# A change to a kernel

A Trainium2 kernel in raw Bass. Each change is traced through the code before it is run; then its result is given, and at the end why.

## The inputs

From the reference program:

~~~python
D_MODEL = 1024
BATCH = 1
SEQ = 128
DEPTH = 2
DEC_BATCH = 1
DEC_SEQ = 1024
PAST_LEN = 128
GRID_W = 64
N_MIXERS = 2
N_HYENA = (DEPTH + 1) // 2
N_SSD = DEPTH // 2
RMS_EPS = 1e-6
HY_SHORT_W = 3
HY_EMB = 33
HY_BANDS = (HY_EMB - 1) // 2
HY_HIDDEN = 64
HY_SHORT_DECAY_FRAC = 0.3
HY_LONG_DECAY_FRAC = 1.5
HY_DECAY_TARGET = 1e-2
HY_MAX_DECAY = math.log(HY_DECAY_TARGET) / HY_SHORT_DECAY_FRAC
HY_MIN_DECAY = math.log(HY_DECAY_TARGET) / HY_LONG_DECAY_FRAC
SSD_D_INNER = 2 * D_MODEL
SSD_HEAD_DIM = 64
SSD_HEADS = SSD_D_INNER // SSD_HEAD_DIM
SSD_GROUPS = 4
SSD_STATE = 128
SSD_CONV_W = 5
SSD_CHUNK = 128
SSD_XBC = SSD_D_INNER + 2 * SSD_GROUPS * SSD_STATE
SSD_IN = SSD_D_INNER + SSD_XBC + 2 * SSD_HEADS
N_EXPERTS = 16
EXPERT_FF = 1024
EC_FACTOR = 2
kernel_name = 'hybrid_hyena_ssd_expert_choice_dit_step'
~~~

The reference program's inputs, by name, type and shape:

~~~text
x_prompt: float32 [1, 128, 1024]
x_sample: float32 [1, 1024, 1024]
state_ssd: float32 [1, 1, 2, 32, 64, 128]
c: float32 [1, 1024]
c_ctx: float32 [1024]
norm_g: float32 [2, 2, 1024]
ada_w: float32 [2, 1024, 6144]
ada_b: float32 [2, 6144]
hy_in_w: float32 [1, 1024, 3072]
hy_in_b: float32 [1, 3072]
hy_short_w: float32 [1, 3, 3072]
hy_short_b: float32 [1, 3072]
hy_f_w1: float32 [1, 33, 64]
hy_f_b1: float32 [1, 64]
hy_f_w2: float32 [1, 64, 64]
hy_f_b2: float32 [1, 64]
hy_f_w3: float32 [1, 64, 2048]
hy_f_freq: float32 [1, 64]
hy_f_bias: float32 [1, 1024]
hy_out_w: float32 [1, 1024, 1024]
ssd_in_w: float32 [1, 1024, 5184]
ssd_conv_w: float32 [1, 5, 3072]
ssd_conv_b: float32 [1, 3072]
ssd_dt_bias: float32 [1, 2, 32]
ssd_A_log: float32 [1, 2, 32]
ssd_D: float32 [1, 32]
ssd_norm_g: float32 [1, 2048]
ssd_out_w: float32 [1, 2048, 1024]
moe_router: float32 [2, 1024, 16]
moe_w_gate: float32 [2, 16, 1024, 1024]
moe_w_up: float32 [2, 16, 1024, 1024]
moe_w_down: float32 [2, 16, 1024, 1024]
final_norm_g: float32 [1024]
~~~

## The kernel

This version passes the check below. Parts that the changes do not touch are left out, as marked.

~~~python
from contextlib import ExitStack
import numpy as np
import concourse.bass as bass
from concourse import mybir
F32 = mybir.dt.float32
F32R = mybir.dt.float32r
U32 = mybir.dt.uint32
ALU = mybir.AluOpType
ACT = mybir.ActivationFunctionType
AX = mybir.AxisListType
P = 128
D = 1024
KD = D // P
TILES = 9
# ... lines 15 to 23 left out
HEADS = 32
HEAD = 64
INNER = 2 * D
GROUPS = 4
XBC_TILES = 24
# ... lines 29 to 47 left out
    def __init__(self, eng, sem, base=0):
        self.eng, self.sem, self.base, self.n = eng, sem, base, 0
# ... lines 50 to 55 left out
class Mem:
# ... lines 57 to 62 left out
    def sb(self, name, shape, dt=F32):
        return self.ctx.enter_context(self.nc.sbuf_tensor(self.prefix + name, shape, dt))
    def psum(self, name="banks"):
        return self.ctx.enter_context(self.nc.psum_tensor(self.prefix + name, [P, 8, HALF], F32))
    def sem(self, name):
        sem = self.nc.alloc_semaphore(name=self.prefix + name)
        self.sems.append(sem)
        return sem
# ... lines 71 to 108 left out
def phase_front(nc, io, keep):
    mod = keep["modulation"]
    rows = mod.rows
    with ExitStack() as ctx:
        m = Mem(nc, ctx, "front_")
        RING = 3
# ... lines 115 to 170 left out
        with nc.Block() as block:
# ... lines 172 to 202 left out
            def _(act):
# ... lines 204 to 216 left out
                def tile_evict(t):
# ... lines 218 to 222 left out
                    for k in range(0, ACT_K):
                        gain, shift = args(t, k)
                        act.activation(hf[:, t % HF, k, :], turned_x(k),
                                       ACT.Identity, bias=shift, scale=gain).then_inc(s_ea, 1)
                def tile_lead(t):
# ... lines 228 to 231 left out
                    act.activation(h_hi[:, :, t * P:(t + 1) * P], hf[:, t % HF, :, :], ACT.Copy).then_inc(s_hi, 1)
# ... lines 233 to 243 left out
                for t in range(TILES + 2):
# ... lines 245 to 250 left out
                    if t in WEIGHTS_BEHIND:
                        q = t - WEIGHTS_BEHIND[0]
                        act.wait_ge(keep["s_hy_w"][q], 16)
                        act.activation(split[:, q, 0, :, :], w[:, q, :, :], ACT.Copy).then_inc(s_wh, 1)
# ... lines 255 to 295 left out
            def _(dve):
# ... lines 297 to 326 left out
                def tile_rest(t):
                    dve.wait_ge(s_hi, t + 1)
                    dve.tensor_tensor(h_lo[:, :, t * P:(t + 1) * P], hf[:, t % HF, :, :],
                                      h_hi[:, :, t * P:(t + 1) * P].bitcast(F32), ALU.subtract).then_inc(s_lo, 1)
# ... lines 331 to 349 left out
                for t in range(TILES + 3):
# ... lines 351 to 358 left out
                    if t - 1 in WEIGHTS_BEHIND:
                        q = t - 1 - WEIGHTS_BEHIND[0]
                        dve.wait_ge(s_wh, q + 1)
                        dve.tensor_tensor(split[:, q, 1, :, :], w[:, q, :, :], split[:, q, 0, :, :].bitcast(F32),
                                          ALU.subtract).then_inc(s_wl, 1)
# ... lines 364 to 372 left out
def phase_norm(nc, io, keep, layer):
    x_rows = io["x_dram"].rearrange("(t p) d -> t p d", p=P)
    with ExitStack() as ctx:
        m = Mem(nc, ctx, f"norm{layer}_")
        RING = 4
# ... lines 378 to 405 left out
        with nc.Block() as block:
# ... lines 407 to 416 left out
            def _(act):
# ... lines 418 to 428 left out
                def tile_evict(t):
# ... lines 430 to 432 left out
                    for k in range(0, 4):
                        gain, shift = args(t, k)
                        act.activation(hf[:, t % HF, k, :], pb[:, 6 + k // 4, (k % 4) * P:(k % 4 + 1) * P],
                                       ACT.Identity, bias=shift, scale=gain).then_inc(s_ea, 1)
                def tile_lead(t):
                    act.wait_ge(s_ea, 4 * t + 4)
                    act.wait_ge(s_ed, 4 * t + 4)
                    act.activation(h_hi[:, :, t * P:(t + 1) * P], hf[:, t % HF, :, :], ACT.Copy).then_inc(s_hi, 1)
# ... lines 441 to 443 left out
                for t in range(TILES + 2):
# ... lines 445 to 450 left out
                    if t == DT_SPLIT_AT:
                        act.wait_ge(keep["s_ssd_wdt"], 48)
                        act.activation(dt_split[:, 0, :, :], wdt[:, :, :], ACT.Copy).then_inc(s_dts, 1)
                    if t == SPLIT_AT:
                        act.wait_ge(keep["s_ssd_w"][0], 16)
                        act.activation(split[:, 0, 0, :, :], w[:, 0, :, :], ACT.Copy).then_inc(s_wh, 1)
# ... lines 457 to 481 left out
            def _(dve):
# ... lines 483 to 498 left out
                def tile_rest(t):
                    dve.wait_ge(s_hi, t + 1)
                    dve.tensor_tensor(h_lo[:, :, t * P:(t + 1) * P], hf[:, t % HF, :, :],
                                      h_hi[:, :, t * P:(t + 1) * P].bitcast(F32), ALU.subtract).then_inc(s_lo, 1)
                for t in range(TILES + 3):
# ... lines 504 to 513 left out
                    if t == SPLIT_AT + 1:
                        dve.wait_ge(s_wh, 1)
                        dve.tensor_tensor(split[:, 0, 1, :, :], w[:, 0, :, :], split[:, 0, 0, :, :].bitcast(F32),
                                          ALU.subtract).then_inc(s_wl, 1)
# ... lines 518 to 522 left out
def phase_hyena_in(nc, io, keep):
    mod = keep["modulation"]
    rows = mod.rows
    with ExitStack() as ctx:
# ... lines 527 to 572 left out
        with nc.Block() as block:
# ... lines 574 to 639 left out
            def _(act):
                def evict(q):
# ... lines 642 to 650 left out
                    bias = prm[:, 2, 72 + part * 8 + blk:73 + part * 8 + blk]
                    act.activation(pad[:, pd, 1:1 + CTX_ROWS], pb[:, bank(q), 0:CTX_ROWS], ACT.Identity, bias=bias)
                    act.activation(pad[:, pd, LAT_AT + 1:THIRD + 3], pb[:, bank(q), CTX_ROWS:THIRD], ACT.Identity, bias=bias)
                    act.activation(pad[:, pd, THIRD + 3:GAPPED + 1].rearrange("p (a c) -> p a c", c=THIRD),
                                   pb[:, bank(q) + 1:bank(q) + 3, 0:THIRD], ACT.Identity, bias=bias).then_inc(s_ev, 1)
                    act.wait_ge(s_ev, q + 1)
                    act.activation(mid[:, pd, :], pad[:, pd, 1:1 + GAPPED], ACT.Identity,
                                   bias=prm[:, 2, 96 + part * 8 + blk:97 + part * 8 + blk],
                                   scale=prm[:, 2, 24 + part * 8 + blk:25 + part * 8 + blk]).then_inc(s_mid, 1)
                def lead(q):
# ... lines 661 to 664 left out
                    act.activation(split[:, q % 2, 0, :, :], w[:, q % 3, :, :], ACT.Copy).then_inc(s_hi, 1)
                def evict_u(blk, gos):
                    b = blk % 2
                    for go in gos:
# ... lines 669 to 672 left out
                        act.activation(u_rows[:, b, tiles[0]:tiles[1], :],
                                       pb[:, 6 + go % 2, 0:(tiles[1] - tiles[0]) * P].rearrange("p (a c) -> p a c", c=P),
                                       ACT.Copy).then_inc(s_ur, 1)
# ... lines 676 to 688 left out
            def _(dve):
                def rest(q):
                    dve.wait_ge(s_hi, q + 1)
                    dve.tensor_tensor(split[:, q % 2, 1, :, :], w[:, q % 3, :, :],
                                      split[:, q % 2, 0, :, :].bitcast(F32), ALU.subtract).then_inc(s_lo, 1)
# ... lines 694 to 758 left out
class Filter:
    PIECES = 3
    WIDTH = FOLD // PIECES
    def __init__(self, nc, m, io, filt, prm, columns, later, mod):
        self.io, self.filt, self.col = io, filt, columns
        self.bias, self.freq = [prm[:, 3, F_ROW + n:F_ROW + n + 1] for n in range(2)], prm[:, 3, F_ROW + 2:F_ROW + 3]
        with ExitStack() as until_lead:
            self.z, arg, turns = [until_lead.enter_context(nc.sbuf_tensor("filter_" + name, shape, F32)) for name, shape in
# ... lines 767 to 806 left out
    def first_angle(self, dve, pb, layer):
        ch = Chain(dve, self.s_dve)
        arg, col = self.arg[layer], self.col
# ... lines 810 to 815 left out
        dve.tensor_scalar(arg[:, :].rearrange("p (a c) -> p a c", c=self.WIDTH), pb[:, 0:self.PIECES, 0:self.WIDTH],
                          self.freq, col[:, layer:1 + layer], ALU.mult, ALU.add).then_inc(self.s_first, 1)
# ... lines 818 to 859 left out
def phase_long_conv(nc, io, keep):
    with ExitStack() as ctx:
        m = Mem(nc, ctx, "conv_")
        with ExitStack() as rounded:
            rates, win_r, ut_r, taps_r, z_r, kf_ctx_r = [
                rounded.enter_context(nc.sbuf_tensor("conv_rounded_" + name, shape, F32R)) for name, shape in CONV_TILES]
# ... lines 866 to 915 left out
        with nc.Block() as block:
# ... lines 917 to 1033 left out
            def _(act):
                act.wait_ge(s_negt, 16)
                with act.Fori(0, 2) as h:
                    act.wait_ge(s_half, h * 64 + 64)
                    for n in range(TAP_TILES):
# ... lines 1039 to 1041 left out
                        act.activation(win[:, n % 2, :], delta, ACT.Exp, scale=negt[:, tt:tt + 1]).then_inc(s_win, 1)
                        if n == 5:
                            act.activation(kf_ctx_r[:, :, :], taps[:, 16:18, :], ACT.Copy).then_inc(s_zh, 1)
                    def lead_filter(n):
                        act.wait_ge(s_zk, h * 8 + (n + 1))
                        act.activation(kf_r[:, n, :, :], z[:, n, :, :], ACT.Copy).then_inc(s_zh, 1)
                    def keep_filter(at):
                        act.wait_ge(s_kd, h * BLOCKS + (at + (2 if ORDER[at] in (2, 4, 6) else 1)))
                        act.activation(kf(ORDER[at]), pb[:, 2 * (at % 3):2 * (at % 3) + 2, :], ACT.Copy).then_inc(s_ke, 1)
                    def lead_input(i):
                        n = INPUT_SUMS[i]
                        act.wait_ge(s_zu, h * 8 + (i + 1))
                        act.activation(lead_in[n], ut[:, 7:9, :] if n == 3 else z[:, n, :, :], ACT.Copy).then_inc(s_zh, 1)
# ... lines 1055 to 1069 left out
                    act.activation(win_r[:, 0, :], ut[:, 0, :], ACT.Copy).then_inc(s_zh, 1)
# ... lines 1071 to 1078 left out
                    for ct in range(CT_HALF):
# ... lines 1080 to 1085 left out
                        act.activation(v[:, 3 * HALF:4 * HALF], pb[:, 6, :], ACT.Copy).then_inc(s_ve, 1)
            @block.vector
            def _(dve):
                tt_ = dve.tensor_tensor
                with dve.Fori(0, 2) as h:
# ... lines 1091 to 1101 left out
                    def rest(out, src, lead, ready):
                        dve.wait_ge(s_zh, h * 18 + ready)
                        tt_(out, src, lead.bitcast(F32), ALU.subtract).then_inc(s_zl, 1)
# ... lines 1105 to 1128 left out
                    tt_(zz(1), a, b, ALU.subtract).then_inc(s_zk, 1)
                    rest_filter(0)
                    rest_filter(1)
                    tt_(zz(2), zz(4), zz(6), ALU.subtract).then_inc(s_zk, 1)
                    tt_(zz(3), zz(7), zz(5), ALU.subtract).then_inc(s_zk, 1)
# ... lines 1134 to 1144 left out
                    stt(zz(5), q(4), -SQ, q(2), ALU.mult, ALU.subtract).then_inc(s_zk, 1)
# ... lines 1146 to 1162 left out
                    tt_(zz(2), x(0), x(2), ALU.subtract).then_inc(s_zu, 1)
                    tt_(x(3), x(3), x(1), ALU.subtract).then_inc(s_zu, 1)
                    tt_(zz(0), a, b, ALU.add).then_inc(s_zu, 1)
                    tt_(zz(1), a, b, ALU.subtract).then_inc(s_zu, 1)
# ... lines 1167 to 1171 left out
                    stt(zz(5), b, -SQ, x(2), ALU.mult, ALU.subtract).then_inc(s_zu, 1)
# ... lines 1173 to 1236 left out
            def _(pool):
                for h in range(2):
                    if h:
                        pool.wait_ge(s_iv, h * CT_HALF)
                    for a, b in zip(FWD_PIECES, FWD_PIECES[1:]):
                        pool.dma_start(rates[:, a:b], io["fwd"][:, a:b]).then_inc(s_fwd, 16)
class Router:
    COLS = 32
    BATCHES = ((0, 5), (5, TILES))
    def __init__(self, m, io, keep, layer, pb, turn_bank, part_bank, small_bank):
# ... lines 1247 to 1279 left out
        self.s_ex = m.sem("exp_ready")
# ... lines 1281 to 1307 left out
    def keep_turned(self, act, t):
# ... lines 1309 to 1311 left out
        act.activation(self.ht[:, :, :].rearrange("p (a k) c -> p a (k c)", a=2), self.turned, ACT.Copy).then_inc(self.s_ht, 1)
    def keep_parts(self, act, t):
# ... lines 1314 to 1316 left out
        act.activation(self.parts[:, :], self.part, ACT.Copy).then_inc(self.s_pk, 1)
    def exps(self, act, n):
        a, b = self.BATCHES[n]
        act.wait_ge(self.s_sh, n + 1)
        act.activation(self.ex[:, a:b, :], self.lg[:, a:b, :], ACT.Exp).then_inc(self.s_ex, 1)
# ... lines 1322 to 1379 left out
    def shift(self, dve, ch, n):
# ... lines 1381 to 1383 left out
        dve.tensor_tensor(self.lg[:, a:b, :], self.lg[:, a:b, :], self.top[:, 0, a:b].unsqueeze(2).broadcast_to([P, b - a, EXPERTS]),
                          ALU.subtract).then_inc(self.s_sh, 1)
    def soft(self, dve, ch, n):
        a, b = self.BATCHES[n]
        dve.wait_ge(self.s_ex, n + 1)
# ... lines 1389 to 1396 left out
def phase_hyena_out(nc, io, keep):
    x_rows = io["x_dram"].rearrange("(t p) d -> t p d", p=P)
    with ExitStack() as ctx:
# ... lines 1400 to 1431 left out
        with nc.Block() as block:
# ... lines 1433 to 1464 left out
            def _(act):
                def lead(t):
# ... lines 1467 to 1470 left out
                    act.activation(g_parts[:, t % 2, 0, :, :], g[:, t % G_RING, :, :], ACT.Copy).then_inc(s_hi, 1)
                for half in range(2):
                    act.wait_ge(s_w[half], 16)
                    for piece in range(W_PIECES):
                        ks, cols = weight_piece(half, piece)
                        act.activation(w_parts[:, 0, ks, cols], w[:, ks, cols], ACT.Copy).then_inc(s_hi, 1)
# ... lines 1477 to 1533 left out
            def _(dve):
# ... lines 1535 to 1541 left out
                def rest(t):
                    dve.wait_ge(s_hi, lead_count(t))
                    dve.tensor_tensor(g_parts[:, t % 2, 1, :, :], g[:, t % G_RING, :, :],
                                      g_parts[:, t % 2, 0, :, :].bitcast(F32), ALU.subtract).then_inc(s_lo, 1)
# ... lines 1546 to 1670 left out
def phase_route(nc, io, keep, layer):
    x_rows = io["x_dram"].rearrange("(t p) d -> t p d", p=P)
    h_rows = io["h_dram"].rearrange("(t p) d -> t p d", p=P)
    with ExitStack() as ctx:
# ... lines 1675 to 1712 left out
        s_ex = m.sem("exp_ready")
# ... lines 1714 to 1716 left out
        with nc.Block() as block:
# ... lines 1718 to 1746 left out
            def _(act):
# ... lines 1748 to 1755 left out
                def turned(t):
# ... lines 1757 to 1759 left out
                    act.activation(ht[:, t % 2, :, :].rearrange("p (a k) c -> p a (k c)", a=2),
                                   pb[:, 2 * (t % 2):2 * (t % 2) + 2, :], ACT.Copy).then_inc(s_ht, 1)
                def keep_parts(t):
# ... lines 1763 to 1765 left out
                    act.activation(parts[:, t % 2, :], pb[:, PART_BANK + t % 2, 0:P], ACT.Copy).then_inc(s_pe, 1)
                def exps(n):
                    a, b = BATCHES[n]
                    act.wait_ge(s_sh, n + 1)
                    act.activation(ex[:, a:b, :], lg[:, a:b, :], ACT.Exp).then_inc(s_ex, 1)
# ... lines 1771 to 1832 left out
            def _(dve):
# ... lines 1834 to 1853 left out
                def shift(n):
# ... lines 1855 to 1857 left out
                    dve.tensor_tensor(lg[:, a:b, :], lg[:, a:b, :], top[:, 0, a:b].unsqueeze(2).broadcast_to([P, b - a, EXPERTS]),
                                      ALU.subtract).then_inc(s_sh, 1)
                def soft(n):
                    a, b = BATCHES[n]
                    dve.wait_ge(s_ex, n + 1)
# ... lines 1863 to 1889 left out
def phase_experts(nc, io, keep, layer):
    with ExitStack() as ctx:
# ... lines 1892 to 1924 left out
        with nc.Block() as block:
# ... lines 1926 to 1965 left out
            def _(pe):
# ... lines 1967 to 1975 left out
                with pe.Fori(0, EXPERTS) as e:
                    pe.wait_ge(s_xt, e * 3 + 3)
                    for f in range(KD):
                        half, col = f // 4, (f % 4) * P
# ... lines 1980 to 2011 left out
            def _(act):
                def keep_rows(e1):
# ... lines 2014 to 2016 left out
                    act.activation(xt[:, 4:8, 0:CAP_LAT], pb[:, 5, :].rearrange("p (a c) -> p a c", c=P), ACT.Copy
                                   ).then_inc(s_xt, 1)
                    act.activation(xt[:, :, CAP_LAT:SLOTS], pb[:, 6, 0:P].rearrange("p (a c) -> p a c", c=CAP_CTX), ACT.Copy
                                   ).then_inc(s_xt, 1)
                def lead(e, half, part):
# ... lines 2022 to 2024 left out
                    act.activation(wd[:, half, 0, ks, :], ring[:, 4 + half, ks, :], ACT.Copy).then_inc(s_wh, 1)
                def hidden(e, f):
                    act.wait_ge(s_hid, e * 16 + (2 * f + 1))
                    act.activation(hid_parts[:, 0, f, :], hid[:, f % 2, :], ACT.Copy).then_inc(s_hh, 1)
# ... lines 2029 to 2042 left out
            def _(dve):
                def rest(e, half, part):
                    dve.wait_ge(s_wh, e * 4 + (2 * half + part + 1))
                    ks = slice(4 * part, 4 * part + 4)
                    dve.tensor_tensor(wd[:, half, 1, ks, :], ring[:, 4 + half, ks, :], wd[:, half, 0, ks, :].bitcast(F32),
                                      ALU.subtract).then_inc(s_wl, 1)
# ... lines 2049 to 2051 left out
                with dve.Fori(0, EXPERTS) as e:
                    for f in range(KD):
# ... lines 2054 to 2060 left out
                        dve.tensor_tensor(hid_parts[:, 1, f, :], hid[:, f % 2, :], hid_parts[:, 0, f, :].bitcast(F32),
                                          ALU.subtract).then_inc(s_hl, 1)
# ... lines 2063 to 2088 left out
R_DT, R_DA, R_CUM, R_W, R_TOT = range(5)
# ... lines 2090 to 2100 left out
def xbc_tile_of(q):
# ... lines 2102 to 2104 left out
    if g == GROUPS:
        return Z_TILES + 2 * GROUPS - 1
# ... lines 2107 to 2110 left out
    if g == GROUPS - 1 and j >= 6:
        return Z_TILES + GROUPS + j - 6
# ... lines 2113 to 2132 left out
GW = INNER // GROUPS
GH = HEADS // GROUPS
def per_head(ap):
    return ap.unsqueeze(2).broadcast_to([P, ap.shape[-1], HEAD])
def by_head(ap):
    return ap.rearrange("p (h c) -> p h c", c=HEAD)
FWD, BWD = 0, 1
U_TURN, U_LAST, U_DECAY, U_ROWS, U_GROUP, GROUP_UNITS = 0, 2, 3, 9, 12, 33
U_B, U_X, U_INIT, U_STEP = 0, (3, 7, 11, 14), (6, 10), 17
def phase_ssd_in(nc, io, keep):
    with ExitStack() as ctx:
# ... lines 2144 to 2150 left out
        eend = m.sb("decay_end", [P, TILES, 2 * HEADS])
# ... lines 2152 to 2175 left out
        s_side = [m.sem(f"side_bank_emptied{b}") for b in range(2)]
# ... lines 2177 to 2182 left out
        prm, rates, tri, ident = keep["prm"], keep["rates"], keep["tri"], keep["ident"]
# ... lines 2184 to 2187 left out
        def S(n):
            return work[0:2 * HEADS, n * TOK:(n + 1) * TOK]
        def bank(q):
            return 3 * (q % 2)
        def side(u):
            return pb[:, 6 + u % 2, :]
        def wait_empty(eng, u):
            if u >= 2:
                eng.wait_ge(s_side[u % 2], u // 2)
        def wait_taken(eng, u):
            eng.wait_ge(s_side[u % 2], u // 2 + 1)
# ... lines 2199 to 2202 left out
        def chunk_of(s, d):
            if s == CTX_SLOT:
                return 0
            return 1 + s if d == FWD else 8 - s
# ... lines 2207 to 2210 left out
        def wait_out_free(act, q):
            if q >= 2:
                act.wait_ge(s_st[q % 2], STORED_BEFORE[q])
            if q >= 2 + LEAD_IN:
                g, j = place(q - 2)
                if j == 0 and g < GROUPS:
# ... lines 2217 to 2219 left out
        with nc.Block() as block:
            @block.sync
            def _(sp):
# ... lines 2223 to 2230 left out
                def keep_init(g, d):
                    wait_taken(sp, unit(g, U_INIT[d]))
                    sp.dma_start(io["s_dram"][1 if d == FWD else 8, :, g, d, :], state[:, d, 0, :]).then_inc(s_kept[d][0], 16)
# ... lines 2234 to 2237 left out
                def keep_step(g, i):
                    for d in range(2):
                        wait_taken(sp, step_unit(g, i, d))
                        sp.dma_start(io["s_dram"][2 + i if d == FWD else 7 - i, :, g, d, :], state[:, d, (i + 1) % 2, :]
# ... lines 2242 to 2255 left out
                for q in range(TILES_IN):
                    if q >= LEAD_IN:
# ... lines 2258 to 2260 left out
                        if j == 5 and g + 1 < GROUPS:
# ... lines 2262 to 2271 left out
                for d in range(2):
                    for b in range(2):
                        sp.wait_ge(s_kept[d][b], 64 * GROUPS)
                sp.wait_ge(s_xs, 16 * GROUPS)
                sp.wait_ge(s_out, 64 * GROUPS)
            @block.tensor
            def _(pe):
# ... lines 2279 to 2288 left out
                def turn_rates(which):
                    for t in range(LAST_TILE):
                        ins = pe.transpose(side(U_TURN + which)[:, t * 64:(t + 1) * 64], S(which)[:, t * P:(t + 1) * P],
                                           ident[0:64, 0:64])
                    ins.then_inc(s_unit, 1)
                def turn_last():
                    wait_empty(pe, U_LAST)
                    for which in range(2):
                        ins = pe.transpose(side(U_LAST)[:, which * 64:(which + 1) * 64], S(which)[:, LAST_TILE * P:TOK],
                                           ident[0:64, 0:64])
                    ins.then_inc(s_unit, 1)
                def cumulate(n):
                    left, back = ((TRI_LE, 0), (TRI_GE, 1), (TRI_GT, 0), (TRI_LT, 1), (None, 0), (None, 1))[n]
                    wait_empty(pe, U_DECAY + n)
                    pe.matmul(side(U_DECAY + n)[:, 0:TILES * HEADS], ones[:, :] if left is None else tri[:, left, :],
                              rates[:, :, R_DA, back * HEADS:(back + 1) * HEADS], start=True, stop=True).then_inc(s_unit, 1)
                def cumulate_rows(n):
                    wait_empty(pe, U_ROWS + n)
                    for t in range(*ROW_PARTS[n]):
                        for back, right in ((0, TRI_LE), (1, TRI_GE)):
                            ins = pe.matmul(pb[back * HEADS:(back + 1) * HEADS, 6 + (U_ROWS + n) % 2, (t % 4) * P:(t % 4 + 1) * P],
                                            rates[:, t, R_DA, back * HEADS:(back + 1) * HEADS], tri[:, right, :],
                                            start=True, stop=True)
                    ins.then_inc(s_unit, 1)
                def turn(q, u, part):
                    pe.wait_ge(s_si, XBC_BEFORE[q] + 1)
                    wait_empty(pe, u)
                    for n, c in enumerate(range(*PARTS[part])):
                        ins = pe.transpose(side(u)[:, n * P:(n + 1) * P], out[:, q % 2, columns(c)], ident)
                    ins.then_inc(s_unit, 1)
                def turn_init(g, d):
# ... lines 2320 to 2322 left out
                    for j in range(4):
                        ins = pe.transpose(side(u)[:, j * P:(j + 1) * P], init[:, d, j, :], ident)
                    ins.then_inc(s_unit, 1)
                def contribute(g, s):
# ... lines 2327 to 2329 left out
                    for d in range(2):
# ... lines 2331 to 2334 left out
                        if s == CTX_SLOT:
                            for j in range(4):
                                ins = pe.matmul(side(u)[:, j * P:(j + 1) * P], xw[:, d, j * P:(j + 1) * P], b_rows,
                                                start=True, stop=True)
                        else:
                            ins = pe.matmul(side(u), b_rows, xw[:, d, :], start=True, stop=True)
# ... lines 2341 to 2390 left out
                product3(pe, lambda piece: pb[0:2 * HEADS, 3 + piece, 0:THIRD], (dt_split[:, 0, :, :], dt_split[:, 1, :, :]),
# ... lines 2392 to 2400 left out
            def _(act):
                ch = Chain(act, s_act)
                def lead(q):
# ... lines 2404 to 2409 left out
                    act.activation(split[:, q % 2, 0, :, :], w[:, q % SSD_RING, :, :], ACT.Copy).then_inc(s_hi, 1)
# ... lines 2411 to 2415 left out
                def xbc_tile(q):
# ... lines 2417 to 2421 left out
                    act.activation(pad[:, b, 2:2 + CTX_ROWS], pb[:, bank(q), 0:CTX_ROWS], ACT.Copy)
                    act.activation(pad[:, b, LAT_AT + 2:THIRD + 4], pb[:, bank(q), CTX_ROWS:THIRD], ACT.Copy)
                    act.activation(pad[:, b, THIRD + 4:GAPPED + 2].rearrange("p (a c) -> p a c", c=THIRD),
                                   pb[:, bank(q) + 1:bank(q) + 3, 0:THIRD], ACT.Copy).then_inc(s_ev, 1)
# ... lines 2426 to 2428 left out
                    act.activation(mid[:, b, :], pad[:, b, 2:2 + GAPPED], ACT.Identity,
                                   bias=prm[:, 1, x:x + 1], scale=prm[:, 0, 2 * XBC_TILES + x:2 * XBC_TILES + x + 1]
# ... lines 2431 to 2433 left out
                    act.wait_ge(s_cv, n + 1)
                    wait_out_free(act, q)
                    act.activation(out[:, q % 2, :], mid[:, n % 2, :], ACT.Silu).then_inc(s_si, 1)
                def decays(n):
                    u = U_DECAY + n
                    slot, back = ((R_CUM, 0), (R_CUM, 1), (None, 0), (None, 1), (R_TOT, 0), (R_TOT, 1))[n]
# ... lines 2440 to 2447 stand in the diff
                    act.activation(S(2)[:, t0 * P:t1 * P], side(u)[0:2 * HEADS, 0:(t1 - t0) * P], ACT.Copy).then_inc(s_side[u % 2], 1)
                def b_rows(g, part):
                    u, (c0, c1) = unit(g, U_B + part), PARTS[part]
                    act.wait_ge(s_unit, u + 1)
                    act.activation(brow[:, c0:c1, :].rearrange("p t c -> p (t c)"), side(u)[:, 0:(c1 - c0) * P], ACT.Copy
                                   ).then_inc(s_side[u % 2], 1)
                def x_rows(g, j, part):
# ... lines 2455 to 2462 left out
                    act.activation(xrow[:, c0:c1, j * P:(j + 1) * P], side(u)[:, 0:(c1 - c0) * P].rearrange("p (t c) -> p t c", c=P),
                                   ACT.Copy).then_inc(s_side[u % 2], 1)
                def first_state(g, d):
# ... lines 2466 to 2470 left out
                    act.activation(state[:, d, 0, :], side(u), ACT.Copy).then_inc(s_side[u % 2], 1)
                def ctx_end(g):
                    for d in range(2):
# ... lines 2474 to 2477 left out
                        act.activation(ctx_state[:, d, :, :].rearrange("p a c -> p (a c)"), side(u), ACT.Copy
                                       ).then_inc(s_side[u % 2], 1)
# ... lines 2480 to 2514 left out
                ch.step(act.activation(hcol[:, 2:3], hcol[:, 1:2], ACT.Exp))
                act.wait_ge(s_dt, 1)
                act.activation(S(0).rearrange("p (a c) -> p a c", c=THIRD), pb[0:2 * HEADS, 3:6, 0:THIRD],
                               ACT.Identity, bias=hcol[:, 0:1]).then_inc(s_dv, 1)
                act.wait_ge(s_dv, 1)
                ch.link(act.activation(S(1), S(0), ACT.Abs))
                ch.link(act.activation(S(2), S(1), ACT.Exp, scale=-1.0))
# ... lines 2522 to 2535 left out
            def _(dve):
                ch = Chain(dve, s_dve)
                def rest(q):
# ... lines 2539 to 2541 left out
                    dve.tensor_tensor(split[:, q % 2, 1, :, :], w[:, q % SSD_RING, :, :], split[:, q % 2, 0, :, :].bitcast(F32),
                                      ALU.subtract).then_inc(s_lo, 1)
# ... lines 2544 to 2556 left out
                def keep_rates(which):
                    u = U_TURN + which
                    dve.wait_ge(s_unit, u + 1)
                    dve.tensor_copy(rates[:, 0:LAST_TILE, which, :], side(u).rearrange("p (a c) -> p a c", c=64)
                                    ).then_inc(s_side[u % 2], 1)
                def keep_last():
                    dve.wait_ge(s_unit, U_LAST + 1)
                    for which in range(2):
                        ins = dve.tensor_copy(rates[:, LAST_TILE, which, :], side(U_LAST)[:, which * 64:(which + 1) * 64])
                    ins.then_inc(s_side[U_LAST % 2], 1)
                def row_weights():
                    wait_taken(dve, U_DECAY + 2)
                    wait_taken(dve, U_DECAY + 3)
                    dve.tensor_tensor(rates[:, :, R_W, :], rates[:, :, R_DT, :], eend[:, :, :], ALU.mult).then_inc(s_rw, 1)
                def weigh(g, s, d):
# ... lines 2572 to 2578 left out
                    h0 = d * HEADS + g * GH
                    dve.tensor_tensor(by_head(xw[:, d, :]), by_head(xrow[:, c, :]), per_head(rates[:, c, R_W, h0:h0 + GH]), ALU.mult
                                      ).then_inc(s_xw, 1)
                def decay(g, i, d):
# ... lines 2583 to 2590 left out
                    h0 = d * HEADS + g * GH
                    dve.tensor_tensor(by_head(state[:, d, nxt, :]), by_head(state[:, d, now, :]),
                                      per_head(rates[:, c, R_TOT, h0:h0 + GH]), ALU.mult).then_inc(s_dec, 1)
                def add(g, i, d):
# ... lines 2595 to 2597 left out
                    dve.tensor_tensor(state[:, d, nxt, :], state[:, d, nxt, :], side(u), ALU.add).then_inc(s_side[u % 2], 1)
                def slot(g, s):
# ... lines 2600 to 2606 left out
                def middle(q):
# ... lines 2608 to 2614 left out
                    if j >= 6:
                        slot(g, 2 * (j - 6))
                    if j == 0:
                        slot(g - 1, 6)
                def end(q):
# ... lines 2620 to 2625 left out
                    if j >= 6:
                        slot(g, 2 * (j - 6) + 1)
# ... lines 2628 to 2676 left out
def phase_scan(nc, io, keep):
    x_rows = io["x_dram"].rearrange("(t p) d -> t p d", p=P)
    N = TILES * GROUPS
    RING = 3
    with ExitStack() as ctx:
        m = Mem(nc, ctx, "scan_")
        w = m.sb("w", [P, Z_TILES, D])
        cum = m.sb("cum", [P, RING, 2, GH, P])
        ec = m.sb("ec", [P, 2, 2 * GH, P])
# ... lines 2686 to 2690 left out
        cbm = m.sb("cbm", [P, 2, 2, P])
        yc = m.sb("yc", [P, RING, 4, P])
        sq = m.sb("sq", [P, GROUPS, GW])
# ... lines 2694 to 2701 left out
        s_w = [m.sem(f"w_in{g}") for g in range(GROUPS)]
        s_gate = m.sem("gate_in")
        s_cum = [m.sem(f"cum_in{b}") for b in range(RING)]
        s_in = [m.sem(f"group_in{b}") for b in range(RING)]
        s_x = [m.sem(f"x_in{b}") for b in range(2)]
        s_st = keep["s_scan_x_stored"]
        s_one = m.sem("ones_ready")
        s_gw = m.sem("w_scaled")
# ... lines 2710 to 2717 stand in the diff
        s_mix = m.sem("mix_ready")
        s_y = m.sem("y_done")
        s_yk = m.sem("y_kept")
        s_zg = m.sem("gated")
        s_sq = m.sem("squared")
        s_pj = m.sem("projected")
# ... lines 2724 to 2730 left out
        rates, ident, tri, prm = keep["rates"], keep["ident"], keep["tri"], keep["prm"]
# ... lines 2732 to 2737 left out
        def group_in(n):
            return sum(48 if k < GROUPS else 64 for k in range(n % RING, n + 1, RING))
        with nc.Block() as block:
            @block.sync
            def _(sp):
                def load(n):
                    t, g, r = n // GROUPS, n % GROUPS, n % RING
                    if n >= RING:
                        sp.wait_ge(s_zg, n - RING + 1)
                    src = bass.AP(io["row_dram"].tensor, (t * 2 * HEADS + g * GH) * P, [[0, P], [HEADS * P, 2], [1, GH * P]])
                    sp.dma_start(cum[:, r, :, :, :].rearrange("p d h l -> p d (h l)"), src).then_inc(s_cum[r], 16)
# ... lines 2749 to 2761 left out
                for n in range(N):
                    load(n)
                    if n < GROUPS:
# ... lines 2765 to 2777 left out
            def _(pe):
# ... lines 2779 to 2784 left out
                def project(n):
                    t, g = n // GROUPS, n % GROUPS
# ... lines 2787 to 2797 left out
                def y(n):
                    t, r, b = n // GROUPS, n % RING, n % 2
                    pe.wait_ge(s_mix, n + 1)
                    if t:
                        pe.wait_ge(s_ce, n - GROUPS + 1)
                    if n >= 2:
                        pe.wait_ge(s_yk, 4 * (n - 1))
                    kinds = [(xdt[:, b, d, :], cum[:, r, d, :, :]) for d in range(2)]
                    if t:
                        kinds = [(sg[:, r, d, :], ec[:, b, d * GH:(d + 1) * GH, :]) for d in range(2)] + kinds
# ... lines 2808 to 2832 left out
            def _(act):
                def start_decays(n):
                    r, b = n % RING, n % 2
                    act.wait_ge(s_cum[r], 16 * (n // RING + 1))
                    act.wait_ge(s_y, n - 1)
                    act.activation(ec[:, b, :, :], cum[:, r, :, :, :].rearrange("p d h l -> p (d h) l"), ACT.Exp).then_inc(s_e, 1)
                def decays(n):
                    t, g, r = n // GROUPS, n % GROUPS, n % RING
# ... lines 2841 to 2855 stand in the diff
                    if t:
                        act.wait_ge(s_red, t)
                    act.activation(sq[:, g, :], yc[:, n % RING, :, :].rearrange("p a l -> p (a l)"), ACT.Square).then_inc(s_sq, 1)
                def root(t):
                    act.wait_ge(s_ss, t + 1)
                    if t:
                        act.wait_ge(s_rcp, t)
                    act.activation(st[:, 0:1], pb[:, STATS_BANK, 0:1], ACT.Sqrt, bias=keep["eps"][:, 0:1], scale=1.0 / INNER
                                   ).then_inc(s_rt, 1)
                for n in range(N + 3):
                    if n < N:
                        decays(n)
                    if GROUPS <= n + 1 < N:
                        start_decays(n + 1)
                    if 1 <= n <= N:
                        square(n - 1)
                    if n >= 6 and n % 4 == 2:
# ... lines 2873 to 2888 stand in the diff
                    if n >= 2:
                        dve.wait_ge(s_y, n - 1)
                    x4 = by_head(xg[:, r, :]).unsqueeze(1).broadcast_to([P, 2, GH, HEAD])
                    dt4 = rates[:, t, R_DT, :].rearrange("p (d h) -> p d h", d=2)[:, :, g * GH:(g + 1) * GH].unsqueeze(3
                                                                                      ).broadcast_to([P, 2, GH, HEAD])
                    dve.tensor_tensor(xdt[:, b, :, :].rearrange("p d (h c) -> p d h c", c=HEAD), x4, dt4, ALU.mult).then_inc(s_xdt, 1)
                    if t:
                        dve.tensor_tensor(ec[:, b, :, :], ec[:, b, :, :], xbc[:, r, CT:CT + 1, :].broadcast_to([P, 2 * GH, P]),
                                          ALU.mult).then_inc(s_ce, 1)
                    dve.wait_ge(s_cb, n + 1)
                    dve.tensor_tensor(cbm[:, b, :, :], pb[:, CB_BANK, 0:P].unsqueeze(1).broadcast_to([P, 2, P]),
                                      tri[:, TRI_LE:TRI_GE + 1:2, :], ALU.mult).then_inc(s_cbm, 1)
                def gating(n):
                    t, g, r = n // GROUPS, n % GROUPS, n % RING
                    dve.wait_ge(s_y, n + 1)
                    if n >= RING:
                        dve.wait_ge(s_pj, n - RING + 1)
                        dve.wait_ge(s_sq, n - RING + 1)
                    for j in range(4):
                        k = 4 * g + j
                        dve.scalar_tensor_tensor(yc[:, r, j, :], xbc[:, r, j, :], keep["d_skip"][:, k:k + 1],
                                                 pb[:, y_bank(n), j * P:(j + 1) * P], ALU.mult, ALU.add).then_inc(s_yk, 1)
                    dve.wait_ge(s_yk, 4 * n + 4)
# ... lines 2912 to 2921 stand in the diff
                        dve.tensor_scalar(w[:, k, :], w[:, k, :], prm[:, 1, XBC_TILES + k:XBC_TILES + k + 1], None, ALU.mult
                                          ).then_inc(s_gw, 1)
                def residual(t):
                    dve.wait_ge(s_rt, t + 1)
                    dve.reciprocal(st[:, 1:2], st[:, 0:1]).then_inc(s_rcp, 1)
                    dve.wait_ge(s_rcp, t + 1)
                    dve.wait_ge(s_pj, 4 * t + 4)
# ... lines 2929 to 2942 left out
                    dve.tensor_tensor(part[:, 0, :], part[:, 0, :], part[:, 1, :], ALU.add).then_inc(s_add, 1)
                    dve.wait_ge(s_add, 3 * t + 2)
                    dve.tensor_tensor(part[:, 1, 0:2 * P], part[:, 0, 0:2 * P], part[:, 0, 2 * P:4 * P], ALU.add).then_inc(s_add, 1)
                    dve.wait_ge(s_add, 3 * t + 3)
                    if t:
                        dve.wait_ge(s_ss, t)
                    dve.tensor_tensor(red[:, :], part[:, 1, 0:P], part[:, 1, P:2 * P], ALU.add).then_inc(s_red, 1)
# ... lines 2950 to 2956 stand in the diff
                    if n < N:
                        mix(n)
                    if n < GROUPS:
                        scale_w(n)
                    if n >= 5 and n % 4 == 1:
                        sum_squares(n // 4 - 1)
                    if n >= 7 and n % 4 == 3:
                        residual(n // 4 - 1)
def phase_final(nc, io, keep):
    x_rows = io["x_dram"].rearrange("(t p) d -> t p d", p=P)
    with ExitStack() as ctx:
# ... lines 2968 to 2979 left out
        with nc.Block() as block:
            @block.sync
            def _(sp):
# ... lines 2983 to 2986 left out
                for t in range(TILES):
                    sp.wait_ge(s_y, t + 1)
                    dst = io["y_prompt"][0] if t == 0 else io["y_sample"][0, (t - 1) * P:t * P, :]
                    sp.dma_start(dst, x[:, t, :]).then_inc(s_out, 16)
                sp.wait_ge(s_out, 16 * TILES)
            @block.scalar
            def _(act):
                for t in range(TILES):
# ... lines 2995 to 2997 left out
                    act.activation(st[:, t, 1:2], st[:, t, 0:1], ACT.Sqrt, bias=keep["eps"][:, 0:1], scale=1.0 / D
# ... lines 2999 to 3008 left out
def build(nc, io):
    with ExitStack() as ctx:
        m = Mem(nc, ctx)
        tri = m.sb("tri", [P, 5, P])
        keep = {
# ... lines 3014 to 3021 left out
            "s_const": ctx.enter_context(nc.semaphore("const_in")),
# ... lines 3023 to 3039 left out
        with nc.sbuf_tensor("hyena_rounded_work", [P, KD * D], F32R) as rounded:
# ... lines 3041 to 3076 left out
        with ExitStack() as ssd:
            keep["rates"] = ssd.enter_context(nc.sbuf_tensor("rates", [P, TILES, 5, 2 * HEADS], F32))
            with ExitStack() as inner:
# ... lines 3080 to 3083 left out
                keep["ssd_wdt"] = early.sb("wdt", [P, KD, 2 * HEADS])
                keep["ssd_hcol"] = early.sb("head_columns", [2 * HEADS, 3])
# ... lines 3086 to 3088 left out
                keep["ssd_dt_split"] = early.sb("wdt_split", [P, 2, KD, 2 * HEADS], F32R)
# ... lines 3090 to 3153 left out
OUTPUTS = {"y_prompt": (1, CTX_ROWS, D), "y_sample": (1, LAT, D), "new_state": (1, 1, 2, HEADS, HEAD, 128)}
SCRATCH = {"vec_dram": (2, 2, 4, D), "x_dram": (TOK, D), "h_dram": (TOK, D),
           "x0_dram": (KD, P, GAPPED), "u_dram": (P, TILES, D), "g_dram": (KD, P, TOK),
           "xbc_dram": (TILES, P, GROUPS, 6, P), "z_dram": (TILES, P, Z_TILES, P), "xrow_dram": (TILES, P, INNER), "s_dram": (TILES, P, GROUPS, 2, INNER // GROUPS),
           "row_dram": (TILES, 2 * HEADS, P)}
# ... lines 3159 to 3173 left out
~~~

## The check

Each version is built for the chip and then run in the instruction-level simulator with its race detector on. The run must end, and the outputs must be finite and agree with the reference within bounds. A version can fail by a data race, a semaphore race, a deadlock, NaN or inf, wrong values, a read of memory that it has not written, or a refusal by the build. The simulator fills memory that was never written with NaN and refuses most reads of bytes that still belong to an earlier tile.

## Change 1, to the kernel above

~~~diff
--- before.py
+++ after.py
@@ -2440,8 +2440,11 @@
                     act.wait_ge(s_unit, u + 1)
                     cols = slice(back * HEADS, (back + 1) * HEADS)
                     dst = eend[:, :, cols] if slot is None else rates[:, :, slot, cols]
-                    act.activation(dst, side(u)[:, 0:TILES * HEADS].rearrange("p (a c) -> p a c", c=HEADS),
-                                   ACT.Copy if slot == R_CUM else ACT.Exp).then_inc(s_side[u % 2], 1)
+                    sums = side(u)[:, 0:TILES * HEADS].rearrange("p (a c) -> p a c", c=HEADS)
+                    if slot == R_CUM:
+                        act.activation(dst, sums, ACT.Identity, scale=-1.0).then_inc(s_side[u % 2], 1)
+                    else:
+                        act.activation(dst, sums, ACT.Exp).then_inc(s_side[u % 2], 1)
                 def keep_rows(n):
                     u, (t0, t1) = U_ROWS + n, ROW_PARTS[n]
                     act.wait_ge(s_unit, u + 1)
@@ -2710,8 +2713,6 @@
         s_cb = m.sem("cb_done")
         s_cbm = m.sem("cb_masked")
         s_e = m.sem("start_decay_ready")
-        s_bx = m.sem("backward_exponents")
-        s_fx = m.sem("forward_exponents")
         s_ex = m.sem("decays_ready")
         s_xdt = m.sem("x_weighted")
         s_ce = m.sem("c_decayed")
@@ -2841,15 +2842,12 @@
                     act.wait_ge(s_cum[r], 16 * (n // RING + 1))
                     if t:
                         act.wait_ge(s_e, n - GROUPS + 1)
-                    for h in range(GH):
-                        col = g * GH + h
-                        ins = act.activation(cum[:, r, FWD, h, :], cum[:, r, FWD, h, :], ACT.Relu,
-                                             bias=rates[:, t, R_CUM, col:col + 1], scale=-1.0)
-                    ins.then_inc(s_fx, 1)
-                    act.wait_ge(s_fx, n + 1)
-                    act.activation(cum[:, r, FWD, :, :], cum[:, r, FWD, :, :], ACT.Exp, scale=-1.0).then_inc(s_ex, 1)
-                    act.wait_ge(s_bx, n + 1)
-                    act.activation(cum[:, r, BWD, :, :], cum[:, r, BWD, :, :], ACT.Exp).then_inc(s_ex, 1)
+                    for d in range(2):
+                        for h in range(GH):
+                            col = d * HEADS + g * GH + h
+                            ins = act.activation(cum[:, r, d, h, :], cum[:, r, d, h, :], ACT.Exp,
+                                                 bias=rates[:, t, R_CUM, col:col + 1])
+                    ins.then_inc(s_ex, 1)
                 def square(n):
                     t, g = n // GROUPS, n % GROUPS
                     act.wait_ge(s_zg, n + 1)
@@ -2873,16 +2871,6 @@
                         root(n // 4 - 1)
             @block.vector
             def _(dve):
-                def exponents(n):
-                    t, g, r = n // GROUPS, n % GROUPS, n % RING
-                    dve.wait_ge(s_cum[r], 16 * (n // RING + 1))
-                    if t:
-                        dve.wait_ge(s_e, n - GROUPS + 1)
-                    for h in range(GH):
-                        col = HEADS + g * GH + h
-                        ins = dve.tensor_scalar(cum[:, r, BWD, h, :], cum[:, r, BWD, h, :], rates[:, t, R_CUM, col:col + 1], 0.0,
-                                                ALU.subtract, ALU.min)
-                    ins.then_inc(s_bx, 1)
                 def prepare(n):
                     t, g, r, b = n // GROUPS, n % GROUPS, n % RING, n % 2
                     dve.wait_ge(s_in[r], group_in(n))
@@ -2912,10 +2900,12 @@
                     dve.tensor_tensor(yc[:, r, :, :], yc[:, r, :, :], zg[:, r, :, :], ALU.mult).then_inc(s_zg, 1)
                 def mix(n):
                     r, b = n % RING, n % 2
-                    dve.wait_ge(s_ex, 2 * n + 2)
+                    dve.wait_ge(s_ex, n + 1)
                     dve.wait_ge(s_cbm, n + 1)
-                    dve.tensor_tensor(cum[:, r, :, :, :], cum[:, r, :, :, :], cbm[:, b, :, :].unsqueeze(2).broadcast_to([P, 2, GH, P]),
-                                      ALU.mult).then_inc(s_mix, 1)
+                    for d in range(2):
+                        ins = dve.scalar_tensor_tensor(cum[:, r, d, :, :], cum[:, r, d, :, :], 1.0,
+                                                       cbm[:, b, d, :].unsqueeze(1).broadcast_to([P, GH, P]), ALU.min, ALU.mult)
+                    ins.then_inc(s_mix, 1)
                 def scale_w(g):
                     dve.wait_ge(s_w[g], 16)
                     for k in range(4 * g, 4 * g + 4):
@@ -2950,7 +2940,6 @@
                 dve.memset(ones[:, :], 1.0).then_inc(s_one, 1)
                 for n in range(N + 4):
                     if n < N:
-                        exponents(n)
                         prepare(n)
                     if 1 <= n <= N:
                         gating(n - 1)
~~~

### Trace

1. The diff, in order.
 - `decays` in `phase_ssd_in`: slot R_CUM is written by Identity with scale -1.0, not Copy; the Exp slots keep their form. One s_side increment either way.
 - Semaphores `s_bx` and `s_fx` go.
 - `decays` in `phase_scan`: 16 ScalarE Exp instructions in place on cum, bias from R_CUM; one s_ex increment per n instead of two.
 - DVE `exponents` goes, with its waits on s_cum and s_e.
 - `mix`: wait s_ex at n+1; two `scalar_tensor_tensor` with min 1.0, then mult by cbm.
 - The call `exponents(n)` goes.

2. Sign of the exponent. Before, forward was `Relu(bias - cum)` then `Exp(-...)`, which is exp(min(c_l - R_s, 0)). Backward was subtract, min 0, Exp, the same form. Now R_CUM holds -R_s, and the skill page on ScalarE gives func(scale * in + bias), so Exp gives exp(c_l - R_s). Then min 1.0 gives exp(min(c_l - R_s, 0)). Both directions agree with the former algebra.

3. Does another reader take R_CUM with its old sign? `row_weights` reads R_DT and eend; `decay` reads R_TOT; `cumulate` reads R_DA; `prepare` reads R_DT. The rows in row_dram come through `keep_rows` from pb into S(2), not from the R_CUM slot. `start_decays` exponentiates those rows in cum, unchanged. Among the printed lines only the scan biases read R_CUM, and all are converted. Columns: backward h uses 32 + g*8 + h, equal to the removed DVE column; forward uses g*8 + h.

4. Is the Identity write legal and still ordered? n=0 and n=1 write rates[:, :, R_CUM, 0:32] and 32:64 from side(3) and side(4), [128, 9, 32], 288 fp32 columns of one bank. The wait on s_unit and the increment of s_side[u % 2] are kept in both branches, so each of the six calls still gives one release. Scale as an immediate without bias is the form `act.activation(S(2), S(1), ACT.Exp, scale=-1.0)` also has.

5. Are the scan reads of cum ordered after the load? ScalarE waits `s_cum[r] >= 16 * (n // RING + 1)`: n=0 slot 0 at 16; n=17 slot 2 at 96; n=35 slot 2 at 192. DVE lost its own wait, but its first touch of cum is `mix(n)`, behind s_ex, which follows the load. `prepare` touches ec, xdt, cbm and other buffers, not cum. That removed wait leaves nothing bare.

6. Can the in-place Exp overtake `start_decays`? For n=4, t=1, the wait is s_e >= 1, given by `start_decays(4)`, called in trip n=3 before `decays(4)`. For n=35 it needs 32, and groups 4 to 35 give 32. The Exp writes cum only after ec was made from it. `start_decays(n + 1)` reads another slot, (n+1) % 3.

7. Counts on s_ex. Trip 0 gives 1, trip 17 gives 18, trip 35 gives 36; `mix` waits 1, 18 and 36. The increment sits on the sixteenth instruction. The PSUM page states that the ScalarE queue is strict FIFO, and the fifteen before it write disjoint 128-element rows and do not read each other. The last increment therefore stands after them. The first 15 carry no increment, and none reads what a neighbour wrote, so the removed s_fx wait guards nothing now: lead and Exp were two passes, and there is one.

8. `mix` operands. in0 is [128, 8, 128]; cbm[:, b, d, :] is [128, 128], unsqueezed at 1 and broadcast to [128, 8, 128]; out equals in0. All in SBUF, start partition 0, so the different-quadrant case does not arise. Op order is (in0 min 1.0) mult cbm, matching the `stt` use elsewhere. d=0 meets the TRI_LE mask and d=1 the TRI_GE mask, as in the former broadcast over [P, 2, GH, P]. The second instruction touches cum d=1 only, and its increment follows the first in queue order. PE waits s_mix n+1; the count stays one per n.

9. Reuse of slots. `load(n)` waits s_zg >= n-2, after `gating(n - 3)`, after s_y: at n=3 it waits 1, at n=35 it waits 33. By then PE has read cum of n-3, and ScalarE and DVE finished earlier. The cbm slot b is rewritten at n+2 by `prepare`, after s_y >= n+1, hence after `mix(n)` through PE. No cycle arises: `decays` itself waits only for the load and s_e; the other waits on ScalarE, s_y >= n-1 in `start_decays` among them, are as before.

10. What does the unclamped Exp yield on the masked side? Forward with s > l gives c_l - R_s positive, up to a sum of 127 steps of |dA|. If that sum passes about 88.7, fp32 Exp gives inf. The next operation takes min(inf, 1.0) = 1.0 and multiplies by a masked 0, giving 0, not NaN. Had the mask been applied first, inf times 0 would be NaN; the order avoids it. The output is finite either way. An inf standing in cum between the two instructions would still count as one "on the way" if the check looks at intermediates.

11. Is 88.7 reached? dA is dt times a rate from `Exp` of hcol[:, 1:2]; the distribution of both inputs is in left-out lines. A mean |dA| of 0.7 over 127 steps is required. The printed lines do not settle it, and they do not say that intermediates are tested for inf.

12. Unmasked entries. For l >= s forward, the exponent is at most rounding above 0, and min 1.0 clips it. Very negative exponents go to 0. Values match the former ones to rounding.

13. Weighing. Order, counts, shapes and signs all close. The riskiest new access is the unclamped Exp in place on cum, closed for the outputs by `ALU.min` before `ALU.mult` in `mix`. The remaining danger is an intermediate inf being reported, which depends on unprinted input magnitudes. The forecast is a pass, with that overflow as the main way to fail.

Verdict before the run: it passes the check (chance of passing: 60 in 100).

### Result

The version produced NaN or inf.

~~~text
NonfiniteError: dt.float32@scan_cum_set+1152:[[6144, 128], [1, 128]]_acted has 3426 nonfinite elements, 20.91064453125%
~~~

## Trying a fix

Step 10 found it and step 11 left its size open. Offset 1152 in scan_cum's 6144-element row is slot 0, BWD, `h` 1; 3426 of 128 × 128 `Exp` results are 20.91%. The bound must precede `Exp`; taking it on the rows keeps the biased `Exp`.

~~~diff
--- before.py
+++ after.py
@@ -2714,4 +2714,5 @@
         s_cbm = m.sem("cb_masked")
         s_e = m.sem("start_decay_ready")
+        s_bnd = m.sem("rows_bounded")
         s_ex = m.sem("decays_ready")
         s_xdt = m.sem("x_weighted")
@@ -2843,9 +2844,10 @@
                     if t:
                         act.wait_ge(s_e, n - GROUPS + 1)
+                    act.wait_ge(s_bnd, n + 1)
                     for d in range(2):
                         for h in range(GH):
                             col = d * HEADS + g * GH + h
                             ins = act.activation(cum[:, r, d, h, :], cum[:, r, d, h, :], ACT.Exp,
-                                                 bias=rates[:, t, R_CUM, col:col + 1])
+                                                 bias=rates[:, t, R_CUM, col:col + 1], scale=-1.0)
                     ins.then_inc(s_ex, 1)
                 def square(n):
@@ -2872,4 +2874,15 @@
             @block.vector
             def _(dve):
+                def bound(n):
+                    t, g, r = n // GROUPS, n % GROUPS, n % RING
+                    dve.wait_ge(s_cum[r], 16 * (n // RING + 1))
+                    if t:
+                        dve.wait_ge(s_e, n - GROUPS + 1)
+                    for d in range(2):
+                        h0 = d * HEADS + g * GH
+                        ins = dve.scalar_tensor_tensor(cum[:, r, d, :, :], cum[:, r, d, :, :], -1.0,
+                                                       rates[:, t, R_CUM, h0:h0 + GH].unsqueeze(2).broadcast_to([P, GH, P]),
+                                                       ALU.mult, ALU.max)
+                    ins.then_inc(s_bnd, 1)
                 def prepare(n):
                     t, g, r, b = n // GROUPS, n % GROUPS, n % RING, n % 2
@@ -2941,4 +2954,5 @@
                 for n in range(N + 4):
                     if n < N:
+                        bound(n)
                         prepare(n)
                     if 1 <= n <= N:
~~~

With R_CUM holding -R, `bound` stores max(-c, -R), and `Exp` with scale -1.0 and that bias gives exp(min(c, R) - R), at most 1. The new `s_bnd` reaches n + 1 before each `Exp`; `bound` uses the waits of the removed `exponents`, so no cycle is expected. Risks are the broadcast operand of `scalar_tensor_tensor`, and the new form of `mix`, which the overflow may have hidden. Both look regular, so a pass is likely. Chance of passing: 86 in 100.

The patched version passed the check.

The run confirms that bounding the rows before the biased `Exp` removes the non-finite values; the patched version was not run on a chip. Every `Exp` argument of `decays` is again at most 0, so the infinity is not formed at all. The `s_e` wait in `bound`, ahead of `prepare`, also orders the `ec` multiply, which neither text of the try names. Given up is the removal of the DVE pass before `Exp`, which now covers both directions, where `exponents` covered only the backward one; the ScalarE `Relu` pass stays removed. `ALU.min` in `mix` is now redundant.

## Why change 1 failed

The rule that decides comes from the message: the activation's own result is tested, so a later `ALU.min` cannot excuse it. Before the change, `ACT.Relu` forward and `ALU.subtract, ALU.min` backward kept every `Exp` argument of `decays` at or below 0.

A second rule concerns `ec`, which ScalarE writes in `start_decays(n)` and DVE multiplies in place in `prepare(n)`. Two engines need a wait between write and use. Before the change it was the `s_e` wait of `exponents(n)`, earlier on the DVE queue.

On a chip (not run), min(inf, 1.0) is 1.0 by ordinary arithmetic and the mask makes it 0, so this overflow likely troubles only the checker.

The trace in hindsight. Step 10 found the mechanism. Step 13 then ranked it below a pass because the final outputs stay finite. The check's list of failures names NaN or inf, and the passing kernel clamped the arguments of both `Exp` instructions of `decays`; both were reasons to rank the overflow higher.

Step 5's "That removed wait leaves nothing bare" holds for the `s_cum` wait alone, and step 13's "Order, counts, shapes and signs all close" is false. The removed `exponents(n)` also carried `dve.wait_ge(s_e, n - GROUPS + 1)`, ahead of `prepare(n)` on the same queue. Without it nothing orders the DVE multiply of `ec[:, b, :, :]` after `start_decays(n)`. The `s_y` wait at n - 1 does not cover that write. Nor does the preceding `mix(n - 1)`, whose `s_ex` count comes from `decays(n - 1)`, before `start_decays(n)` on ScalarE; `s_cb` is waited later. That is a second fault, a data race, which the failing run did not report.

To carry over. When a clamp moves from before an Exp to after it, make sure that the Exp argument cannot overflow, on the masked entries too, because the simulator tests each activation's result. When a helper with waits is deleted, check what later instructions on that engine relied on those waits.
